# Order of weight conversion and projection evacuation in the ScalarE dense loop, and the place of the key duplication among the VectorE table steps

A Trainium2 kernel in raw Bass, reviewed for correctness before it was run.

## The reference

~~~python
import jax
import jax.numpy as jnp
from jax import lax
import numpy as np
D_MODEL = 1024
BATCH = 1
SEQ = 128
DEPTH = 2
DEC_BATCH = 1
DEC_SEQ = 256
PAST_LEN = 128
GRID_W = 64
HEAD_DIM = 64
ROPE_BASE = 10000.0
QBLOCK = 128
A_HEADS = 8
A_KV_HEADS = 2
WINDOW = 128
B_HEADS = 8
B_DK = 64
B_DV = 64
RET_CHUNK = 128
C_HEADS = 16
NB_ROWS = 8
NB_COLS = 16
D_FF = 2816
N_EXPERTS = 8
TOP_K = 2
D_FF_EXPERT = 2816
N_EVEN = (DEPTH + 1) // 2
N_ODD = DEPTH // 2
EPS = 1e-6
NEG = -1e30
A_Q = A_HEADS * HEAD_DIM
A_KV = A_KV_HEADS * HEAD_DIM
B_QK = B_HEADS * B_DK
B_V = B_HEADS * B_DV
IN_EVEN = A_Q + 2 * A_KV + 2 * B_QK + 2 * B_V
MIX_EVEN = A_Q + B_V
C_W = C_HEADS * HEAD_DIM
kernel_name = 'hybrid_diffusion_prefix_step'
def _rmsnorm(x, g):
    xf = x.astype(jnp.float32)
    y = xf * lax.rsqrt(jnp.mean(xf * xf, axis=-1, keepdims=True) + EPS)
    return (y * g.astype(jnp.float32)).astype(x.dtype)
def _adaln(cvec, w, b):
    m = (jax.nn.silu(cvec) @ w + b).reshape(-1, 1, 6 * D_MODEL)
    return jnp.split(m, 6, axis=-1)
def _modulate(h, shift, scale):
    return h * (1 + scale) + shift
def _rotate_half(x, ang):
    f = ang.shape[-1]
    xf = x.astype(jnp.float32)
    x1, x2 = xf[..., :f], xf[..., f:]
    cos = jnp.cos(ang)[:, None, :]
    sin = jnp.sin(ang)[:, None, :]
    return jnp.concatenate([x1 * cos - x2 * sin, x1 * sin + x2 * cos], axis=-1).astype(x.dtype)
def _rope2d(x):
    T = x.shape[1]
    half = HEAD_DIM // 2
    nf = half // 2
    t = jnp.arange(T)
    row = (t // GRID_W).astype(jnp.float32)
    col = (t % GRID_W).astype(jnp.float32)
    inv = ROPE_BASE ** (-jnp.arange(nf, dtype=jnp.float32) / nf)
    return jnp.concatenate([_rotate_half(x[..., :half], row[:, None] * inv),
                            _rotate_half(x[..., half:], col[:, None] * inv)], axis=-1)
def _softmax_sink(s, sink):
    if sink is None:
        return jax.nn.softmax(s, axis=-1)
    col = jnp.broadcast_to(sink, s.shape[:-1] + (1,))
    return jax.nn.softmax(jnp.concatenate([col, s], axis=-1), axis=-1)[..., 1:]
def _context_attention(q, k, v, sink):
    B, L, H, d = q.shape
    G = k.shape[2]
    rep = H // G
    nb = L // QBLOCK
    qb = q.reshape(B, nb, QBLOCK, G, rep, d).transpose(1, 0, 2, 3, 4, 5)
    sink_b = None if sink is None else sink.astype(jnp.float32).reshape(1, G, rep, 1, 1)
    def block(qblk):
        s = jnp.einsum('bqgrd,bkgd->bgrqk', qblk, k, preferred_element_type=jnp.float32) * d ** -0.5
        p = _softmax_sink(s, sink_b)
        return jnp.einsum('bgrqk,bkgd->bqgrd', p.astype(v.dtype), v)
    o = lax.map(block, qb)
    return o.transpose(1, 0, 2, 3, 4, 5).reshape(B, L, H * d)
def _window_attention(q, k, v, ck, cv, sink):
    B, T, H, d = q.shape
    G = k.shape[2]
    rep = H // G
    nb = T // QBLOCK
    Lc = ck.shape[1]
    def band(x):
        xp = jnp.pad(x, ((0, 0), (QBLOCK, QBLOCK), (0, 0), (0, 0))).reshape(B, nb + 2, QBLOCK, G, d)
        return jnp.concatenate([xp[:, :-2], xp[:, 1:-1], xp[:, 2:]], axis=2)
    kb, vb = band(k), band(v)
    qb = q.reshape(B, nb, QBLOCK, G, rep, d)
    scale = d ** -0.5
    s_loc = jnp.einsum('bnqgrd,bnkgd->bngrqk', qb, kb, preferred_element_type=jnp.float32) * scale
    s_ctx = jnp.einsum('bnqgrd,bkgd->bngrqk', qb, ck, preferred_element_type=jnp.float32) * scale
    n = jnp.arange(nb)[:, None, None]
    qpos = n * QBLOCK + jnp.arange(QBLOCK)[None, :, None]
    kpos = n * QBLOCK - QBLOCK + jnp.arange(3 * QBLOCK)[None, None, :]
    mask = (jnp.abs(kpos - qpos) <= WINDOW) & (kpos >= 0) & (kpos < T)
    s_loc = jnp.where(mask[None, :, None, None], s_loc, NEG)
    sink_b = sink.astype(jnp.float32).reshape(1, 1, G, rep, 1, 1)
    p = _softmax_sink(jnp.concatenate([s_ctx, s_loc], axis=-1), sink_b).astype(v.dtype)
    o = (jnp.einsum('bngrqk,bkgd->bnqgrd', p[..., :Lc], cv)
         + jnp.einsum('bngrqk,bnkgd->bnqgrd', p[..., Lc:], vb))
    return o.reshape(B, T, H * d)
def _retention_scan(q, k, v, log_g, s0):
    B, H, T, dk = q.shape
    dv = v.shape[-1]
    C = RET_CHUNK
    n = T // C
    idx = jnp.arange(C, dtype=jnp.float32)
    lg = log_g[:, None]
    q_dec = jnp.exp(lg * (idx + 1.0))[:, :, None]
    k_dec = jnp.exp(lg * (C - 1.0 - idx))[:, :, None]
    diff = idx[:, None] - idx[None, :]
    dmask = jnp.where(diff >= 0, jnp.exp(log_g[:, None, None] * jnp.maximum(diff, 0.0)), 0.0)
    chunk_dec = jnp.exp(log_g * C)[:, None, None]
    def chunks(x):
        return x.reshape(B, H, n, C, x.shape[-1]).transpose(2, 0, 1, 3, 4)
    def step(S, inp):
        qc, kc, vc = inp
        att = jnp.einsum('bhqd,bhkd->bhqk', qc, kc) * dmask
        o = jnp.einsum('bhqk,bhkv->bhqv', att, vc) + jnp.einsum('bhqd,bhdv->bhqv', qc * q_dec, S)
        S = S * chunk_dec + jnp.einsum('bhkd,bhkv->bhdv', kc * k_dec, vc)
        return S, o
    S, o = lax.scan(step, s0, (chunks(q), chunks(k), chunks(v)))
    return o.transpose(1, 2, 0, 3, 4).reshape(B, H, T, dv), S
def _retention_branch(qr, kr, vr, gr, lg_f, lg_b, s0f, s0b):
    B, L, _ = qr.shape
    def heads(x, dh):
        return x.reshape(B, L, B_HEADS, dh).transpose(0, 2, 1, 3).astype(jnp.float32)
    q = heads(qr, B_DK)
    k = heads(kr, B_DK) * B_DK ** -0.5
    v = heads(vr, B_DV)
    lf = jax.nn.log_sigmoid(lg_f.astype(jnp.float32))
    lb = jax.nn.log_sigmoid(lg_b.astype(jnp.float32))
    of, sf = _retention_scan(q, k, v, lf, s0f.astype(jnp.float32))
    ob, sb = _retention_scan(q[:, :, ::-1], k[:, :, ::-1], v[:, :, ::-1], lb, s0b.astype(jnp.float32))
    o = of + ob[:, :, ::-1]
    mu = jnp.mean(o, axis=-1, keepdims=True)
    var = jnp.mean(jnp.square(o - mu), axis=-1, keepdims=True)
    o = (o - mu) * lax.rsqrt(var + EPS)
    o = o.transpose(0, 2, 1, 3).reshape(B, L, B_V).astype(gr.dtype)
    return jax.nn.silu(gr) * o, sf.astype(qr.dtype), sb.astype(qr.dtype)
def _even_project(h, w_in):
    B, L, _ = h.shape
    sizes = [A_Q, A_KV, A_KV, B_QK, B_QK, B_V, B_V]
    offs = [int(o) for o in np.cumsum(sizes)[:-1]]
    qa, ka, va, qr, kr, vr, gr = jnp.split(h @ w_in, offs, axis=-1)
    qa = qa.reshape(B, L, A_HEADS, HEAD_DIM)
    ka = ka.reshape(B, L, A_KV_HEADS, HEAD_DIM)
    va = va.reshape(B, L, A_KV_HEADS, HEAD_DIM)
    return qa, ka, va, qr, kr, vr, gr
def _even_mixer_context(h, w_in, w_out, sink, lg_f, lg_b):
    B = h.shape[0]
    qa, ka, va, qr, kr, vr, gr = _even_project(h, w_in)
    oa = _context_attention(qa, ka, va, sink)
    zero = jnp.zeros((B, B_HEADS, B_DK, B_DV), jnp.float32)
    orr, sf, sb = _retention_branch(qr, kr, vr, gr, lg_f, lg_b, zero, zero)
    out = jnp.concatenate([oa, orr], axis=-1) @ w_out
    return out, ka, va, sf, sb
def _even_mixer_latent(h, ck, cv, s0f, s0b, w_in, w_out, sink, lg_f, lg_b):
    qa, ka, va, qr, kr, vr, gr = _even_project(h, w_in)
    oa = _window_attention(_rope2d(qa), _rope2d(ka), va, ck, cv, sink)
    orr, _, _ = _retention_branch(qr, kr, vr, gr, lg_f, lg_b, s0f, s0b)
    return jnp.concatenate([oa, orr], axis=-1) @ w_out
def _odd_project(h, w_qkv):
    B, L, _ = h.shape
    q, k, v = jnp.split(h @ w_qkv, 3, axis=-1)
    shp = (B, L, C_HEADS, HEAD_DIM)
    return q.reshape(shp), k.reshape(shp), v.reshape(shp)
def _odd_mixer_context(h, w_qkv, w_out):
    q, k, v = _odd_project(h, w_qkv)
    return _context_attention(q, k, v, None) @ w_out, k, v
def _neighborhood_attention(q, k, v, ck, cv, rpb):
    B, T, H, d = q.shape
    R = T // GRID_W
    WR = min(NB_ROWS, R)
    Lc = ck.shape[1]
    r = jnp.arange(R)
    krow = jnp.clip(r - WR // 2, 0, R - WR)[:, None] + jnp.arange(WR)[None, :]
    cq = jnp.arange(GRID_W)
    cstart = jnp.clip(cq - NB_COLS // 2, 0, GRID_W - NB_COLS)
    col_ok = (cq[None, :] >= cstart[:, None]) & (cq[None, :] < cstart[:, None] + NB_COLS)
    qg = q.reshape(B, R, GRID_W, H, d)
    kg = k.reshape(B, R, GRID_W, H, d)[:, krow]
    vg = v.reshape(B, R, GRID_W, H, d)[:, krow]
    scale = d ** -0.5
    s_nb = jnp.einsum('brqhd,brjkhd->brhqjk', qg, kg, preferred_element_type=jnp.float32) * scale
    dr = krow - r[:, None] + NB_ROWS - 1
    dc = jnp.clip(cq[None, :] - cq[:, None], 1 - NB_COLS, NB_COLS - 1) + NB_COLS - 1
    bias = rpb.astype(jnp.float32)[:, dr[:, None, :, None], dc[None, :, None, :]]
    s_nb = s_nb + bias.transpose(1, 0, 2, 3, 4)[None]
    s_nb = jnp.where(col_ok[:, None, :], s_nb, NEG).reshape(B, R, H, GRID_W, WR * GRID_W)
    s_ctx = jnp.einsum('brqhd,bkhd->brhqk', qg, ck, preferred_element_type=jnp.float32) * scale
    p = jax.nn.softmax(jnp.concatenate([s_ctx, s_nb], axis=-1), axis=-1).astype(v.dtype)
    p_nb = p[..., Lc:].reshape(B, R, H, GRID_W, WR, GRID_W)
    o = (jnp.einsum('brhqk,bkhd->brqhd', p[..., :Lc], cv)
         + jnp.einsum('brhqjk,brjkhd->brqhd', p_nb, vg))
    return o.reshape(B, T, H * d)
def _odd_mixer_latent(h, ck, cv, w_qkv, w_out, rpb):
    q, k, v = _odd_project(h, w_qkv)
    return _neighborhood_attention(q, k, v, ck, cv, rpb) @ w_out
def _swiglu(h, w_gu, w_down):
    g, u = jnp.split(h @ w_gu, 2, axis=-1)
    return (jax.nn.silu(g) * u) @ w_down
def _moe(h, w_router, w_gu, w_down):
    logits = jnp.einsum('bld,de->ble', h, w_router, preferred_element_type=jnp.float32)
    top_v, top_i = lax.top_k(logits, TOP_K)
    gates = jax.nn.softmax(top_v, axis=-1)
    comb = jnp.sum(jax.nn.one_hot(top_i, N_EXPERTS, dtype=jnp.float32) * gates[..., None], axis=-2)
    comb = comb.astype(h.dtype)
    out = jnp.zeros_like(h)
    for e in range(N_EXPERTS):
        out = out + comb[..., e:e + 1] * _swiglu(h, w_gu[e], w_down[e])
    return out
def setup_inputs(seed: int = 0) -> dict:
    key = jax.random.key(seed)
    ks = jax.random.split(key, 32)
    def nrm(i, shape, scale):
        return jax.random.normal(ks[i], shape, jnp.float32) * scale
    D = D_MODEL
    base = jnp.asarray(np.log(2.0 ** (5 + np.arange(B_HEADS)) - 1.0), jnp.float32)
    return {
        'x_prompt': nrm(0, (BATCH, SEQ, D), 1.0),
        'x_sample': nrm(1, (DEC_BATCH, DEC_SEQ, D), 1.0),
        'cache_a_k': nrm(2, (DEC_BATCH, N_EVEN, PAST_LEN, A_KV_HEADS, HEAD_DIM), 1.0),
        'cache_a_v': nrm(3, (DEC_BATCH, N_EVEN, PAST_LEN, A_KV_HEADS, HEAD_DIM), 1.0),
        'state_ret_fwd': nrm(4, (DEC_BATCH, N_EVEN, B_HEADS, B_DK, B_DV), 1.0),
        'state_ret_bwd': nrm(5, (DEC_BATCH, N_EVEN, B_HEADS, B_DK, B_DV), 1.0),
        'cache_c_k': nrm(6, (DEC_BATCH, N_ODD, PAST_LEN, C_HEADS, HEAD_DIM), 1.0),
        'cache_c_v': nrm(7, (DEC_BATCH, N_ODD, PAST_LEN, C_HEADS, HEAD_DIM), 1.0),
        'c': nrm(8, (DEC_BATCH, D), 1.0),
        'c_ctx': nrm(9, (D,), 1.0),
        'mod_w': nrm(10, (DEPTH, D, 6 * D), D ** -0.5),
        'mod_b': nrm(11, (DEPTH, 6 * D), 0.02),
        'norm1_g': 1.0 + nrm(12, (DEPTH, D), 0.02),
        'norm2_g': 1.0 + nrm(13, (DEPTH, D), 0.02),
        'final_g': 1.0 + nrm(14, (D,), 0.02),
        'ev_w_in': nrm(15, (N_EVEN, D, IN_EVEN), D ** -0.5),
        'ev_w_out': nrm(16, (N_EVEN, MIX_EVEN, D), MIX_EVEN ** -0.5),
        'ev_sink': nrm(17, (N_EVEN, A_HEADS), 0.5),
        'ev_ret_logit_fwd': base + nrm(18, (N_EVEN, B_HEADS), 0.1),
        'ev_ret_logit_bwd': base + nrm(19, (N_EVEN, B_HEADS), 0.1),
        'ev_ffn_w_gu': nrm(20, (N_EVEN, D, 2 * D_FF), D ** -0.5),
        'ev_ffn_w_down': nrm(21, (N_EVEN, D_FF, D), D_FF ** -0.5),
        'od_w_qkv': nrm(22, (N_ODD, D, 3 * C_W), D ** -0.5),
        'od_w_out': nrm(23, (N_ODD, C_W, D), C_W ** -0.5),
        'od_rpb': nrm(24, (N_ODD, C_HEADS, 2 * NB_ROWS - 1, 2 * NB_COLS - 1), 0.1),
        'od_w_router': nrm(25, (N_ODD, D, N_EXPERTS), D ** -0.5),
        'od_moe_w_gu': nrm(26, (N_ODD, N_EXPERTS, D, 2 * D_FF_EXPERT), D ** -0.5),
        'od_moe_w_down': nrm(27, (N_ODD, N_EXPERTS, D_FF_EXPERT, D), D_FF_EXPERT ** -0.5),
    }
def reference(x_prompt, x_sample, cache_a_k, cache_a_v, state_ret_fwd, state_ret_bwd, cache_c_k, cache_c_v,
              c, c_ctx, mod_w, mod_b, norm1_g, norm2_g, final_g, ev_w_in, ev_w_out, ev_sink,
              ev_ret_logit_fwd, ev_ret_logit_bwd, ev_ffn_w_gu, ev_ffn_w_down, od_w_qkv, od_w_out, od_rpb,
              od_w_router, od_moe_w_gu, od_moe_w_down):
    xp, xs = x_prompt, x_sample
    a_k, a_v, r_f, r_b, c_k, c_v = [], [], [], [], [], []
    for i in range(DEPTH):
        j = i // 2
        mp = _adaln(c_ctx, mod_w[i], mod_b[i])
        ms = _adaln(c, mod_w[i], mod_b[i])
        hp = _modulate(_rmsnorm(xp, norm1_g[i]), mp[0], mp[1])
        hs = _modulate(_rmsnorm(xs, norm1_g[i]), ms[0], ms[1])
        if i % 2 == 0:
            op, ka, va, sf, sb = _even_mixer_context(hp, ev_w_in[j], ev_w_out[j], ev_sink[j],
                                                     ev_ret_logit_fwd[j], ev_ret_logit_bwd[j])
            os_ = _even_mixer_latent(hs, cache_a_k[:, j], cache_a_v[:, j], state_ret_fwd[:, j],
                                     state_ret_bwd[:, j], ev_w_in[j], ev_w_out[j], ev_sink[j],
                                     ev_ret_logit_fwd[j], ev_ret_logit_bwd[j])
            a_k.append(ka)
            a_v.append(va)
            r_f.append(sf)
            r_b.append(sb)
        else:
            op, kc, vc = _odd_mixer_context(hp, od_w_qkv[j], od_w_out[j])
            os_ = _odd_mixer_latent(hs, cache_c_k[:, j], cache_c_v[:, j], od_w_qkv[j], od_w_out[j], od_rpb[j])
            c_k.append(kc)
            c_v.append(vc)
        xp = xp + mp[2] * op
        xs = xs + ms[2] * os_
        hp = _modulate(_rmsnorm(xp, norm2_g[i]), mp[3], mp[4])
        hs = _modulate(_rmsnorm(xs, norm2_g[i]), ms[3], ms[4])
        if i % 2 == 0:
            fp = _swiglu(hp, ev_ffn_w_gu[j], ev_ffn_w_down[j])
            fs = _swiglu(hs, ev_ffn_w_gu[j], ev_ffn_w_down[j])
        else:
            fp = _moe(hp, od_w_router[j], od_moe_w_gu[j], od_moe_w_down[j])
            fs = _moe(hs, od_w_router[j], od_moe_w_gu[j], od_moe_w_down[j])
        xp = xp + mp[5] * fp
        xs = xs + ms[5] * fs
    y_prompt = _rmsnorm(xp, final_g)
    y_sample = _rmsnorm(xs, final_g)
    new_a_k = jnp.stack(a_k, axis=1)
    new_a_v = jnp.stack(a_v, axis=1)
    new_ret_fwd = jnp.stack(r_f, axis=1)
    new_ret_bwd = jnp.stack(r_b, axis=1)
    new_c_k = jnp.stack(c_k, axis=1)
    new_c_v = jnp.stack(c_v, axis=1)
    return (y_prompt, y_sample, new_a_k, new_a_v, new_ret_fwd, new_ret_bwd, new_c_k, new_c_v)
_drawn_inputs = setup_inputs
def setup_inputs(seed=0):
    import zlib
    import numpy as np
    out = dict(_drawn_inputs(seed))
    spreads = {}
    factors = {'final_g': 7.888, 'ev_sink': 8.0, 'od_rpb': 3.055}
    for name, (base, spread) in spreads.items():
        noise = np.random.default_rng([zlib.crc32(name.encode()), seed]).standard_normal(out[name].shape)
        drawn = base * np.exp(spread * noise) if base else spread * noise
        out[name] = jnp.asarray(drawn.astype(out[name].dtype))
    for name, factor in factors.items():
        out[name] = (out[name] * factor).astype(out[name].dtype)
    return out
~~~

## The kernel before

This version passed the check below.

Parts that the change does not touch are left out, as marked.

~~~python
from contextlib import ExitStack
import numpy as np
import concourse.bass as bass
from concourse import mybir
F32 = mybir.dt.float32
F32R = mybir.dt.float32r
I32 = mybir.dt.int32
U32 = mybir.dt.uint32
ALU = mybir.AluOpType
ACT = mybir.ActivationFunctionType
AX = mybir.AxisListType.X
P = 128
D = 1024
KD = D // P
T = 3
DH = 64
GRID_W = 64
A_HEADS, A_KV_HEADS, B_HEADS, C_HEADS = 8, 2, 8, 16
A_Q, A_KV, B_W = A_HEADS * DH, A_KV_HEADS * DH, B_HEADS * DH
NB_ROWS, NB_COLS = 8, 16
C_W = C_HEADS * DH
IN_EVEN = A_Q + 2 * A_KV + 4 * B_W
O_QA, O_KA, O_VA = 0, A_Q, A_Q + A_KV
O_QR = O_VA + A_KV
O_KR, O_VR, O_GR = O_QR + B_W, O_QR + 2 * B_W, O_QR + 3 * B_W
FF = 2816
E = 8
EPS = 1e-6
NEG = -1e30
SCALE = DH ** -0.5
RAW = 6
HL = 3
BLK = 1024
SB = 4
FS = 512
NS = -(-FF // FS)
FF_PH = []
for _s in range(NS):
    for _g in range(2):
        _n = min(FS, FF - _s * FS)
        _j = FF_PH[-1][2] + FF_PH[-1][3] if FF_PH else 0
        FF_PH.append((_s, _g, _j, KD * _n // BLK, _s * FS, _n))
GB = FF_PH[-1][2] + FF_PH[-1][3]
DB = FF // P
EB = GB + DB
MOD_CH, MOD_STEP = 12, 3
B_MOD0 = 0
B_MOD1 = B_MOD0 + MOD_CH * SB
MOD_EARLY, MOD_PER = 2, 2
IN_BLOCKS = IN_EVEN * KD // BLK
B_OUT0 = B_MOD1 + MOD_CH * SB + IN_BLOCKS
N_MOD1, N_IN = [B_MOD1 + b for b in range(MOD_EARLY * SB)], []
while len(N_MOD1) + len(N_IN) < MOD_CH * SB + IN_BLOCKS:
    N_IN.append(B_MOD1 + len(N_MOD1) + len(N_IN))
    for _ in range(min(MOD_PER, MOD_CH * SB - len(N_MOD1))):
        N_MOD1.append(B_MOD1 + len(N_MOD1) + len(N_IN))
assert len(N_IN) == IN_BLOCKS and SB % MOD_PER == 0
B_FFN = B_OUT0 + 2 * SB
B_QKV = B_FFN + EB
B_OUT1 = B_QKV + 6 * SB
B_MOE = B_OUT1 + 2 * SB
assert IN_EVEN % 512 == 256 and EB % RAW == 0 and EB % HL == 0 and (MOD_STEP * SB) % RAW == 0
PADW = 127
DR = 7
CONSTS = {}
_at = 0
for _name, _n in (("ident", P), ("ones", P), ("before", P), ("slots", T * P), ("experts", E), ("sel", 4 * P),
                  ("ropec", 2 * DH), ("ropes", 2 * DH), ("mask0", 2 * 3 * P), ("ahead", P), ("behind", P),
                  ("is_ahead", P), ("is_behind", P), ("decay_at", 2 * P), ("kcol", 2), ("cmask", GRID_W)):
    CONSTS[_name] = (_at, _n)
    _at += _n
NCONST = _at
def constants():
# ... lines 74 to 81 left out
    put("slots", np.tile(np.arange(T * P), (P, 1)))
    put("experts", np.tile(np.arange(E), (P, 1)))
# ... lines 84 to 99 left out
    d = i[None, :] - i[:, None]
    put("ahead", np.maximum(d, 0))
    put("behind", np.maximum(-d, 0))
    put("is_ahead", d >= 0)
    put("is_behind", d <= 0)
    put("decay_at", np.tile(np.concatenate([i + 1, P - i]), (P, 1)))
# ... lines 106 to 112 left out
def build(nc, a, outs):
# ... lines 114 to 117 left out
    mods = nc.dram_tensor("mods_scratch", [4, 2 * MOD_CH * 512], F32).ap()
    padded = nc.dram_tensor("rpb_scratch", [C_HEADS * DR, PADW], F32).ap()
    with ExitStack() as ctx:
        def sem(name):
            return ctx.enter_context(nc.semaphore(name))
# ... lines 123 to 131 left out
        first = ctx.enter_context(nc.sbuf_tensor("first", [P, 8], F32))
# ... lines 133 to 135 left out
        rawb = sb("rawb", [P, RAW, BLK])
        whi = sb("whi", [P, HL, BLK], F32R)
        wlo = sb("wlo", [P, HL, BLK], F32R)
        hT_hi = sb("hT_hi", [P, KD, T * P], F32R)
        hT_lo = sb("hT_lo", [P, KD, T * P], F32R)
# ... lines 141 to 210 left out
        SS = sb("SS", [P, 2, 4, DH])
# ... lines 212 to 234 left out
        ps = ctx.enter_context(nc.psum_tensor("ps", [P, 8, 512], F32))
# ... lines 236 to 347 left out
        def slot_h(b):
            return (b if b < B_MOE else b - B_MOE) % HL
        def slot_r(b):
            return (b if b < B_MOE else b - B_MOE) % RAW
        def conv_hi(act, b, n=None, loads=None):
            s, r = slot_r(b), slot_h(b)
# ... lines 354 to 361 left out
        class Ahead:
            def __init__(self, eng, conv, start):
                self.eng, self.conv, self.b = eng, conv, start
            def to(self, end):
                while self.b < end:
                    self.conv(self.eng, self.b)
# ... lines 368 to 385 left out
        def chunks(numbers, ncols):
            out, at = [], 0
            for o in range(0, ncols, 512):
                n = min(512, ncols - o)
                k = KD * n // BLK
                out.append((numbers[at:at + k], o, n))
                at += k
            return out
        IN_CH = chunks(N_IN, IN_EVEN)
        QKV_CH = chunks(range(B_QKV, B_OUT1), 3 * C_W)
        OUT_CH = [chunks(range(B_OUT0, B_FFN), D), chunks(range(B_OUT1, B_MOE), D)]
# ... lines 397 to 402 left out
        BEFORE = [sum(b % RAW == s for b in range(B_MOE)) for s in range(RAW)]
# ... lines 404 to 408 left out
        G_END = {ph[2] + ph[3]: ph[0] for ph in FF_PH if ph[1] == 0}
        U_END = {ph[2] + ph[3]: ph[0] for ph in FF_PH if ph[1] == 1}
        TURN = {ph[2] + ph[3] - 1: ph[0] - 1 for ph in FF_PH if ph[1] == 0 and ph[0]}
        TURN[GB + 3] = NS - 1
        WIDTH = {ph[0]: ph[5] for ph in FF_PH}
        Y_LAST = 1
        SCATTER = {b: i for i, b in enumerate((4, 5, 6, 7, 9, 10))}
        OH_TURN = {GB + 5 + 2 * t: t for t in range(T)}
        ONE_HOT = GB + 10
        GATHER = {GB + 12: 0, GB + 14: 1}
# ... lines 419 to 426 left out
        GM_DONE = [0, T * len(IN_CH)]
        block = ctx.enter_context(nc.Block())
        @block.sync
        def _(sp):
# ... lines 431 to 436 left out
            def load_mod1(b):
                c, i = b // SB, b % SB
                load(N_MOD1[b], kn(mod_w[1])[:, 2 * i:2 * i + 2, 512 * c:512 * (c + 1)])
            def load_chunks(ch, w):
                for bs, o, n in ch:
                    rows = BLK // n
                    for i, b in enumerate(bs):
# ... lines 444 to 470 left out
            load_chunks(OUT_CH[1], w_out1[0])
            sp.wait_ge(lo_done, B_MOE + RAW)
            with sp.Fori(0, E) as e:
                load_ff(B_MOE, moe_gu[0, bass.ds(e, 1)].rearrange("e d n -> (e d) n"),
                        moe_down[0, bass.ds(e, 1)].rearrange("e d n -> (e d) n"), n0=e * EB + B_MOE)
        @block.gpsimd
        def _(pool):
# ... lines 478 to 597 left out
        def _(pe):
# ... lines 599 to 635 left out
            def mod1(b):
# ... lines 637 to 648 left out
                mm.then_inc(pe_used, 1)
            def dense(ch, base, gates=None):
                for c, (bs, o, n) in enumerate(ch):
                    if c == 1 and gates is not None:
                        pe.wait_ge(gate_ev, gates)
# ... lines 654 to 668 left out
            def attention(lay):
# ... lines 670 to 735 left out
                N = 6 * npair
# ... lines 737 to 874 left out
            def expert(nt, e):
# ... lines 876 to 881 left out
                def between(b):
# ... lines 883 to 892 left out
                    if b in GATHER:
                        pe.wait_ge(oht_ev, e * T + T)
                        pe.wait_ge(oh_v, e + 2)
                        gather(0, GATHER[b]).then_inc(ga_ps, ga_inc(nt, GATHER[b]))
                feed(nt, B_MOE, e * EB + B_MOE, e + 1, between)
                for t in range(nt - 1):
                    pe.wait_ge(y_lo, y_at(nt, e, t))
# ... lines 900 to 954 left out
                for k in range(KD):
                    mm = mm3(ps[:, t, 0:E], hT_hi[:, k, t * P:(t + 1) * P], hT_lo[:, k, t * P:(t + 1) * P],
                             wr_hi[:, k, :], wr_lo[:, k, :], k == 0, k == KD - 1)
                mm.then_inc(lo_ps, 1)
            pe.wait_ge(rt_v, 2)
            pe.wait_ge(gate_ev, 4)
            for t in range(T):
                for m in range(t + 1):
                    mm = nc.tensor.matmul(ps[:, 3 + t, 0:E], cst("before") if m == t else cst("ones"), msk[:, m, :],
                                          start=(m == 0), stop=(m == t))
            for m in range(T):
                mm = nc.tensor.matmul(ps[:, 6, 0:E], cst("ones"), msk[:, m, :], start=(m == 0), stop=(m == T - 1))
            mm.then_inc(pos_ps, 1)
            pe.wait_ge(routed, 1)
            pe.wait_ge(oh_v, 1)
            for half in range(2):
                gather(0, half).then_inc(ga_ps, 1)
            with pe.Fori(0, E) as e:
                n_tok = pe.value_load(counts[0:1, bass.ds(e, 1)], min_val=0, max_val=T * P)
                with pe.If(n_tok < P + 1):
                    expert(1, e)
                with pe.Else():
                    with pe.If(n_tok < 2 * P + 1):
                        expert(2, e)
                    with pe.Else():
                        expert(3, e)
                    pe.nop()
            for i in range(6):
                scatter_last(T, E, i)
        @block.scalar
        def _(act):
            chain = Chain(act, ach)
            def norm_stats(n):
                for t in range(T):
                    if n == 0 and t == 0:
                        act.wait_ge(x_in, 32)
                    elif n in (1, 2, 3):
                        act.wait_ge(x_upd, 6 * n - 4 + 2 * t if n == 2 else 6 * n - 2 + t)
                    elif n == 4:
                        act.wait_ge(x_upd, 18 + t + 1)
                    nc.scalar.activation(h[:, t, :], x[:, t, :], ACT.Square, accum_out=st[:, t:t + 1]).then_inc(nsq, 1)
                act.wait_ge(nms, n + 1)
                nc.scalar.activation(st[:, 6:9], st[:, 3:6], ACT.Sqrt).then_inc(nsd, 1)
            def split_rows(n):
                act.wait_ge(mg_v, n + 1)
                nc.scalar.activation(sel_r[:, :], cst("sel"), ACT.Copy)
                nc.scalar.activation(mr_hi[:, :], mrow[:, :], ACT.Copy).then_inc(mr_h, 1)
            def turn_in(n):
                for t in range(T):
                    for kh in range(2):
                        act.wait_ge(tin_ps, 6 * n + 2 * t + kh + 1)
                        nc.scalar.activation(hT_hi[:, 4 * kh:4 * kh + 4, t * P:(t + 1) * P],
                                             ps[:, (2 * t) % 4 + kh, :].rearrange("p (k n) -> p k n", n=P), ACT.Copy)\
                            .then_inc(tin_hi, 1)
            def norm(n, turn):
                norm_stats(n)
                turn_in(turn)
                act.wait_ge(gate_ps, n + 1)
                nc.scalar.activation(gate[:, :, :], ps[:, 4:8, :].rearrange("p (a b) n -> p a (b n)", a=2), ACT.Copy)\
                    .then_inc(gate_ev, 1)
            def mod1(b):
                ahead.to(N_MOD1[b] + 1 + HL)
                c = b // SB
                if b % SB == SB - 1:
                    act.wait_ge(pe_used, N_MOD1[b] + 1 + HL)
                    act.wait_ge(mod_out, 16 * (MOD_CH // MOD_STEP + (c if c >= MOD_EARLY else 0)))
                    nc.scalar.activation(mod_buf(c), ps[0:4, mod_bank(c), :], ACT.Copy).then_inc(mod_ev, 1)
            def dense(ch, base, proj, extra=None):
                for c, (bs, o, n) in enumerate(ch):
                    for b in bs:
                        ahead.to(min(b + 1 + HL, B_MOE))
                        if b == bs[-1] and proj is not None:
                            for t in range(T):
                                idx = T * c + t
                                act.wait_ge(pe_used, b + 1 + HL)
                                nc.scalar.activation(proj[:, t, o:o + n], ps[:, idx % 6, 0:n], ACT.Copy).then_inc(gm_ev, 1)
                        for m in mod_behind(b):
                            mod1(m)
                    if extra is not None:
                        extra(c)
            def tables(c):
                if c == 0:
                    act.wait_ge(tb_v, 1)
                    chain(nc.scalar.activation(lgt[:, :, :], lgt[:, :, :], ACT.Exp, scale=-1.0))
                    nc.scalar.activation(lgt[:, :, :], lgt[:, :, :], ACT.Ln, bias=1.0).then_inc(tb_a, 1)
                if c == 1:
                    act.wait_ge(tb_v, 2)
                if 1 <= c <= 2:
                    for hd in range(4 * (c - 1), 4 * c):
                        nc.scalar.activation(dm[:, hd, :], cst("ahead"), ACT.Exp, scale=logd[:, 1, hd:hd + 1])
                        nc.scalar.activation(dm2[:, hd, :], cst("behind"), ACT.Exp, scale=logd[:, 2, hd:hd + 1])
                if c != 3:
                    return
                for d in range(2):
                    for i in range(4):
                        nc.scalar.activation(dq[:, d, i, :], cst("decay_at")[:, d * P:(d + 1) * P], ACT.Exp,
                                             scale=logd[:, 0, 4 * d + i:4 * d + i + 1])
                nc.scalar.activation(cdec[:, :, :], logd[:, 0, :].rearrange("p (a b) -> p a b", a=2), ACT.Exp,
                                     scale=float(P))
                nc.scalar.activation(kdec[:, :, :], kdec[:, :, :], ACT.Exp).then_inc(tb_a, 1)
            def attention(lay):
                npair, u0, p0, m0 = (4, 0, 0, 0) if lay == 0 else (8, 24, 4, 12)
                def prep(i):
                    if lay == 1 or i % 2 == 0:
                        ki = i // 2 if lay == 0 else 2 + i
                        sl = ki % 2 if lay == 0 else i % 2
                        act.wait_ge(at_trk, ki + 1)
                        nc.scalar.activation(kT[:, sl, :], ps[:, 4, :], ACT.Copy).then_inc(at_kT, 1)
                    act.wait_ge(at_trq, p0 + i + 1)
                    nc.scalar.activation(qT[:, i % 2, :], ps[:, 5, 0:T * P], ACT.Copy).then_inc(at_qT, 1)
                def exps(n):
                    t, u, g = n % 6 // 2, n % 2, u0 + n
                    m = m0 + n // 2
                    w = P if t == 0 else 3 * P
                    act.wait_ge(at_m, g + 1)
                    if g >= 2:
                        act.wait_ge(at_pt, g - 1)
                    if u == 0 and m >= 3:
                        act.wait_ge(at_done, m - 2)
                    nc.scalar.activation(s_p[:, g % 2, 0:w], s_sc[:, g % 2, 0:w], ACT.Exp, bias=a_neg[:, m % 3, u:u + 1],
                                         accum_out=a_sum[:, m % 3, u:u + 1]).then_inc(at_e, 1)
                def evac(n):
                    g = u0 + n
                    w = P if n % 6 // 2 == 0 else 3 * P
                    act.wait_ge(at_pt, g + 1)
                    nc.scalar.activation(s_pT[:, g % 2, 0:w], ps[:, 2 + g % 2, 0:w], ACT.Copy).then_inc(at_ptev, 1)
                N = 6 * npair
                prep(0)
                for n in range(N + 2):
                    if n >= 2:
                        evac(n - 2)
                    if n < N:
                        exps(n)
                        if lay == 0 and n % 2 == 1:
                            m = n // 2
                            act.wait_ge(at_zs, m + 1)
                            nc.scalar.activation(a_es[:, m % 3, :], a_es[:, m % 3, :], ACT.Exp).then_inc(at_es, 1)
                    if n % 6 == 3 and n // 6 + 1 < npair:
                        prep(n // 6 + 1)
            def retention():
                act.wait_ge(u_ps, 3)
                for d, z in ((0, 0), (1, 2)):
                    nc.scalar.activation(up[:, d, :, :], ps[:, z, 0:4 * DH].rearrange("p (a b) -> p a b", b=DH), ACT.Copy)\
                        .then_inc(up_ev, 1)
                for i in range(4):
                    act.wait_ge(r_tr, i + 1)
                    nc.scalar.activation(rqT[:, i % 2, :], ps[:, 0, 0:T * P], ACT.Copy).then_inc(r_q, 1)
# ... lines 1102 to 1106 left out
            def feed(nt, b0, n0, u, conv, between=None):
# ... lines 1108 to 1111 left out
                for b in range(EB):
                    conv(b + HL)
                    if b in TURN:
                        s, n = TURN[b], WIDTH[TURN[b]]
# ... lines 1116 to 1120 left out
                    if b in G_END:
                        s, n = G_END[b], WIDTH[G_END[b]]
                        act.wait_ge(pe_used, b0 + b + HL if n0 is None else n0 + (b + HL))
                        for t in range(nt):
                            nc.scalar.activation(sg[:, t, 0:n], ps[:, t, 0:n], ACT.Silu).then_inc(sg_a, inc(t))
                    if between is not None:
                        between(b)
            def loop_conv(e):
                done = [HL]
                def to(end, next_too=False):
                    while done[0] < (end if next_too else min(end, EB)):
                        j = done[0]
                        conv_hi(act, B_MOE + j, e * EB + (B_MOE + j),
                                (e * (EB // RAW) + (BEFORE[j % RAW] + j // RAW + 1)) * 16)
                        done[0] += 1
                return to
            def gathered(t, half, n, inc):
                act.wait_ge(ga_ps, n)
                nc.scalar.activation(hT_hi[:, 4 * half:4 * half + 4, t * P:(t + 1) * P],
                                     ps[:, 6 + half, :].rearrange("p (k n) -> p k n", n=P), ACT.Copy).then_inc(ga_hi, inc)
            def take_y(nt, e, t):
                own = t >= 0
                act.wait_ge(pe_used, e * EB + (B_MOE + HL + (EB if own else 0)))
                b = down_bank(nt, t) if own else 4
                nc.scalar.activation(y_of(fT_hi, nt - 1 - t if own else 0),
                                     ps[:, b:b + 2, :].rearrange("p a n -> p (a n)"), ACT.Copy)\
                    .then_inc(y_hi, 1 if own else T + 1 - nt)
            def expert(nt, e):
# ... lines 1149 to 1151 left out
                def between(b):
# ... lines 1153 to 1159 left out
                    if b in GATHER:
                        half = GATHER[b]
                        gathered(0, half, e * 6 + (7 + half), ga_inc(nt, half))
                feed(nt, B_MOE, e * EB + B_MOE, e + 1, conv, between)
                for t in range(nt - 1):
                    take_y(nt, e, t)
                with act.If(e < E - 1):
                    conv(EB + HL, next_too=True)
            act.wait_ge(cc_t, 1)
            nc.scalar.activation(ccol[:, :], ps[:, 6, 0:16], ACT.Silu).then_inc(cc_silu, 1)
# ... lines 1170 to 1172 left out
            with act.Fori(0, MOD_CH // MOD_STEP) as it:
# ... lines 1174 to 1176 left out
                for c in range(MOD_STEP):
                    while j < min((c + 1) * SB + HL, MOD_STEP * SB):
                        conv(j)
                        j += 1
                    act.wait_ge(pe_used, it * (MOD_STEP * SB) + ((c + 1) * SB + HL))
                    if c == 0:
                        act.wait_ge(mst_free, it + 1)
                    nc.scalar.activation(mst[:, c, :], ps[0:4, c, :], ACT.Copy).then_inc(mod_ev, 1)
            ahead = Ahead(act, conv_hi, B_MOD1)
            for b in range(MOD_EARLY * SB):
                mod1(b)
# ... lines 1188 to 1197 left out
            norm(1, 2)
            feed(T, B_FFN, None, None, lambda end: ahead.to(min(B_FFN + end, B_MOE)))
            split_rows(2)
            ahead.to(B_QKV + HL)
            norm(2, 3)
            dense(QKV_CH, GM_DONE[1], proj1)
# ... lines 1204 to 1211 left out
            nc.scalar.activation(rt[:, 1, :], rt[:, 0, :], ACT.Exp).then_inc(rt_a, 1)
            act.wait_ge(pe_used, B_MOE + HL)
            for j in range(HL):
                conv_hi(act, B_MOE + j, None, (BEFORE[j] + 1) * 16)
            act.wait_ge(routed, 1)
            for half in range(2):
# ... lines 1218 to 1231 left out
        def _(dve):
            chain = Chain(dve, dch)
            def scale_rows(n):
                dve.wait_ge(g_in, 16 * (n + 1))
                dve.wait_ge(m_in, 96 * (n + 1))
                nc.vector.tensor_tensor(mrow[96:102, :], mrow[32:38, :], gbc[32:38, :], ALU.mult).then_inc(mg_v, 1)
            def split_rows(n):
                dve.wait_ge(mr_h, n + 1)
                nc.vector.tensor_tensor(mr_lo[:, :], mrow[:, :], mr_hi[:, :].bitcast(F32), ALU.subtract).then_inc(mr_l, 1)
            def norm_rows(n):
                dve.wait_ge(nsq, T * (n + 1))
                nc.vector.tensor_scalar(st[:, 3:6], st[:, 0:3], 1.0 / D, EPS, ALU.mult, ALU.add).then_inc(nms, 1)
                dve.wait_ge(nsd, n + 1)
                chain(nc.vector.reciprocal(st[:, 9:12], st[:, 6:9]))
                if n == 4:
                    dve.wait_ge(g_in, 16 * (n + 1))
                for t in range(T):
                    kind = min(t, 1)
                    if n < 4:
                        dve.wait_ge(bc_ps, 2 * n + kind + 1)
                    by = gbc[:, :] if n == 4 else ps[:, 4 * kind:4 * kind + 2, :].rearrange("p a n -> p (a n)")
                    ins = nc.vector.scalar_tensor_tensor(out=h[:, t, :], in0=x[:, t, :], scalar=st[:, 9 + t:10 + t],
                                                         in1=by, op0=ALU.mult, op1=ALU.mult)
                    if n == 4:
                        ins.then_inc(h_rows, 1)
                        continue
                    chain(ins)
                    nc.vector.tensor_tensor(h[:, t, :], h[:, t, :], ps[:, 4 * kind + 2:4 * kind + 4, :]
                                            .rearrange("p a n -> p (a n)"), ALU.add).then_inc(h_rows, 1)
            def turn_in(n):
                for t in range(T):
                    for kh in range(2):
                        dve.wait_ge(tin_hi, 6 * n + 2 * t + kh + 1)
                        sl = (slice(None), slice(4 * kh, 4 * kh + 4), slice(t * P, (t + 1) * P))
                        nc.vector.tensor_tensor(hT_lo[sl], ps[:, (2 * t) % 4 + kh, :].rearrange("p (k n) -> p k n", n=P),
                                                hT_hi[sl].bitcast(F32), ALU.subtract).then_inc(tin_lo, 1)
            def norm(n, turn):
                norm_rows(n)
                turn_in(turn)
            def dense(ch, extra=None):
                for c, (bs, o, n) in enumerate(ch):
                    for b in bs:
                        ahead.to(min((N_MOD1[mod_behind(b)[-1]] if mod_behind(b) else b) + 1 + HL, B_MOE))
                    if extra is not None:
                        extra(c)
            def residual(ch, n):
                dve.wait_ge(gate_ev, n + 1)
                for c, (bs, o, w) in enumerate(ch):
                    for t in range(T):
                        idx = T * c + t
                        dve.wait_ge(pe_used, bs[-1] + 1 + HL)
                        add_to_x(t, slice(o, o + w), ps[:, idx, 0:w])
            def add_to_x(t, cols, src):
                chain(nc.vector.tensor_tensor(tmp_w[:, t, cols], src, gate[:, min(t, 1), cols], ALU.mult))
                nc.vector.tensor_tensor(x[:, t, cols], x[:, t, cols], tmp_w[:, t, cols], ALU.add).then_inc(x_upd, 1)
            def tables(c):
                if c == 0:
                    dve.wait_ge(lg_in, 96)
                    dve.wait_ge(more_in, 16)
                    nc.vector.scalar_tensor_tensor(out=lgt[:, :, :], in0=lg[:, :, :], scalar=-1.0, in1=lg[:, :, :],
                                                   op0=ALU.mult, op1=ALU.max).then_inc(tb_v, 1)
                    chain(nc.vector.tensor_scalar(logd[:, :, :], lg[:, :, :], 0.0, None, ALU.min))
                if c == 1:
                    dve.wait_ge(tb_a, 1)
                    chain(nc.vector.tensor_tensor(logd[:, :, :], logd[:, :, :], lgt[:, :, :], ALU.subtract))
                    for d in range(2):
                        ins = nc.vector.tensor_scalar(kdec[:, d, :], logd[:, 1 + d, :], cst("kcol")[:, d:d + 1], None,
                                                      ALU.mult)
                    ins.then_inc(tb_v, 1)
                if c in (2, 3):
                    rotary(c - 1)
                if c != 4:
                    return
                double_keys()
                dve.wait_ge(tb_a, 2)
                def over_heads(name):
                    return cst(name).unsqueeze(1).to_broadcast([P, B_HEADS, P])
                chain(nc.vector.tensor_tensor(dm[:, :, :], dm[:, :, :], over_heads("is_ahead"), ALU.mult))
                chain(nc.vector.tensor_tensor(dm2[:, :, :], dm2[:, :, :], over_heads("is_behind"), ALU.mult))
                chain(nc.vector.tensor_tensor(dm[:, :, :], dm[:, :, :], dm2[:, :, :], ALU.add))
                chain(nc.vector.tensor_scalar(kdec[:, :, :], kdec[:, :, :], SCALE, None, ALU.mult))
                dve.wait_ge(kv_in, 48)
                chain(nc.vector.tensor_scalar(sinks[:, 1, :], sinks[:, 0, :], -1.0, None, ALU.mult))
            def rotary(t):
                dve.wait_ge(gm_ev, 2 * T)
                nh = (A_Q + A_KV) // DH
                v = proj0[:, t, 0:nh * DH].rearrange("p (n d) -> p n d", d=DH)
                cos = cst("ropec").rearrange("p (t d) -> p t d", t=2)[:, t - 1].unsqueeze(1).to_broadcast([P, nh, DH])
                chain(nc.vector.tensor_tensor(rot[:, 0, :].rearrange("p (n d) -> p n d", d=DH), v, cos, ALU.mult))
                v4 = proj0[:, t, 0:nh * DH].rearrange("p (n a b) -> p n a b", a=4, b=DH // 4)
                r4 = rot[:, 1, :].rearrange("p (n a b) -> p n a b", a=4, b=DH // 4)
                s4 = cst("ropes").rearrange("p (t a b) -> p t a b", t=2, a=4)[:, t - 1]
                for q in range(2):
                    sn = s4[:, q::2, :].unsqueeze(1).to_broadcast([P, nh, 2, DH // 4])
                    chain(nc.vector.tensor_tensor(r4[:, :, q::2, :], v4[:, :, 1 - q::2, :], sn, ALU.mult))
                nc.vector.tensor_tensor(proj0[:, t, 0:nh * DH], rot[:, 0, :], rot[:, 1, :], ALU.add).then_inc(rope_done, 1)
                dve.wait_ge(rope_done, t)
            def double_keys():
                dve.wait_ge(kv_in, 48)
                for c, src in enumerate((ck0[:, :], proj0[:, 1, O_KA:O_VA], proj0[:, 2, O_KA:O_VA], proj0[:, 0, O_KA:O_VA])):
                    s3 = src.rearrange("p (g d) -> p g d", g=2)
                    nc.vector.tensor_copy(kdup[:, c, :].rearrange("p (g u d) -> p g u d", g=2, u=2),
                                          s3.unsqueeze(2).to_broadcast([P, 2, 2, DH])).then_inc(kdup_v, 1)
            def attention(lay):
                npair, u0, m0 = (4, 0, 0) if lay == 0 else (8, 24, 12)
                proj = proj0 if lay == 0 else proj1
                def scaled(n):
                    i, t, u = n // 6, n % 6 // 2, n % 2
                    g, m = u0 + n, m0 + n // 2
                    w = P if t == 0 else 3 * P
                    dve.wait_ge(at_s, g + 1)
                    if g >= 2:
                        dve.wait_ge(at_e, g - 1)
                    if t == 0:
                        nc.vector.tensor_scalar(s_sc[:, g % 2, 0:w], ps[:, g % 2, 0:w], SCALE, None, ALU.mult)\
                            .then_inc(at_sc, 1)
                    else:
                        if lay == 1 and t == 1 and u == 0:
                            dve.wait_ge(bm_ok, i + 1)
                        mask = cst("mask0").rearrange("p (t n) -> p t n", t=2)[:, t - 1] if lay == 0 else \
                            bm[:, i % 2, t - 1, u, :]
                        nc.vector.scalar_tensor_tensor(out=s_sc[:, g % 2, :], in0=ps[:, g % 2, 0:w], scalar=SCALE,
                                                       in1=mask, op0=ALU.mult, op1=ALU.add).then_inc(at_sc, 1)
                    dve.wait_ge(at_sc, g + 1)
                    ins = nc.vector.reduce_max(a_neg[:, m % 3, u:u + 1], s_sc[:, g % 2, 0:w], AX, negate=True)
                    if lay == 0:
                        chain(ins)
                        hd = 2 * i + u
                        ins = nc.vector.tensor_tensor(a_neg[:, m % 3, u:u + 1], a_neg[:, m % 3, u:u + 1],
                                                      sinks[:, 1, hd:hd + 1], ALU.min)
                    ins.then_inc(at_m, 1)
                    if lay == 0 and u == 1:
                        dve.wait_ge(at_m, g + 1)
                        nc.vector.tensor_tensor(a_es[:, m % 3, :], a_neg[:, m % 3, :], sinks[:, 0, 2 * i:2 * i + 2],
                                                ALU.add).then_inc(at_zs, 1)
                def finish(k):
                    i, t, m = k // 3, k % 3, m0 + k
                    tot = a_sum[:, m % 3, :]
                    if lay == 0:
                        dve.wait_ge(at_es, k + 1)
                        chain(nc.vector.tensor_tensor(a_rec[:, m % 3, :], tot, a_es[:, m % 3, :], ALU.add))
                        tot = a_rec[:, m % 3, :]
                    dve.wait_ge(at_o, m + 1)
                    chain(nc.vector.reciprocal(a_rec[:, m % 3, :], tot))
# ... lines 1376 to 1379 left out
                N = 6 * npair
# ... lines 1381 to 1434 left out
            def feed(nt, n0, u, conv, between=None):
# ... lines 1436 to 1439 left out
                for b in range(EB):
                    conv(b + HL)
                    if b in TURN:
                        s, n = TURN[b], WIDTH[TURN[b]]
# ... lines 1444 to 1449 left out
                    if b in U_END:
                        s, n = U_END[b], WIDTH[U_END[b]]
                        dve.wait_ge(pe_used, n0 + (b + HL))
                        for t in range(nt):
                            dve.wait_ge(sg_a, at(T * s + t + 1))
# ... lines 1455 to 1458 left out
            def loop_conv(e):
                done = [HL]
                def to(end, next_too=False):
                    while done[0] < (end if next_too else min(end, EB)):
                        conv_lo(dve, B_MOE + done[0], e * EB + (B_MOE + done[0]))
                        done[0] += 1
                return to
            def one_hot(e):
                for m in range(T):
# ... lines 1468 to 1486 left out
            def expert(nt, e):
# ... lines 1488 to 1490 left out
                def between(b):
# ... lines 1492 to 1499 left out
                    if b in GATHER:
                        half = GATHER[b]
                        gathered(0, half, e * 6 + (7 + half), ga_inc(nt, half))
                feed(nt, e * EB + B_MOE, e + 1, conv, between)
                for t in range(nt - 1):
                    split_y(nt, e, t)
# ... lines 1506 to 1508 left out
                with dve.If(e < E - 1):
                    conv(EB + HL, next_too=True)
            def route():
                dve.wait_ge(wr_v, 1)
# ... lines 1513 to 1544 left out
            nc.vector.memset(first[:, 0:1], 0.0).then_inc(lo_done, RAW)
            nc.vector.memset(first[:, 1:2], 0.0).then_inc(pe_used, HL)
            nc.vector.memset(first[:, 2:3], 0.0).then_inc(mst_free, 1)
            nc.vector.memset(first[:, 3:4], 0.0).then_inc(mod_ev, MOD_STEP)
# ... lines 1549 to 1552 left out
            with dve.Fori(0, MOD_CH // MOD_STEP) as it:
                for j in range(MOD_STEP * SB):
                    conv_lo(dve, j, it * (MOD_STEP * SB) + j)
            ahead = Ahead(dve, conv_lo, B_MOD1)
            ahead.to(N_MOD1[MOD_EARLY * SB - 1] + 1 + HL)
            dve.wait_ge(ones_in, 48)
            scale_rows(0)
# ... lines 1560 to 1572 left out
            scale_rows(2)
            feed(T, B_FFN, None, lambda end: ahead.to(min(B_FFN + end, B_MOE)))
            split_rows(2)
            ahead.to(B_QKV + HL)
            dve.wait_ge(gate_ev, 2)
            for t in range(T):
                for half in range(2):
                    dve.wait_ge(pe_used, B_FFN + EB + HL)
                    add_to_x(t, slice(512 * half, 512 * (half + 1)), ps[:, 2 * t + half, :])
            norm(2, 3)
# ... lines 1583 to 1592 left out
            one_hot(0)
            for j in range(HL):
                conv_lo(dve, B_MOE + j)
            for half in range(2):
                gathered(0, half, half + 1, 1)
# ... lines 1598 to 1612 left out
            for t in range(T):
                chain(nc.vector.tensor_tensor(acc[:, t, :], acc[:, t, :], gate[:, min(t, 1), :], ALU.mult))
                nc.vector.tensor_tensor(x[:, t, :], x[:, t, :], acc[:, t, :], ALU.add).then_inc(x_upd, 1)
            norm_rows(4)
_INS = ['x_prompt', 'x_sample', 'cache_a_k', 'cache_a_v', 'state_ret_fwd', 'state_ret_bwd', 'cache_c_k',
# ... lines 1618 to 1620 left out
_OUTS = [(1, 128, 1024), (1, 256, 1024), (1, 1, 128, 2, 64), (1, 1, 128, 2, 64), (1, 1, 8, 64, 64),
         (1, 1, 8, 64, 64), (1, 1, 128, 16, 64), (1, 1, 128, 16, 64)]
def kernel(**inputs):
# ... lines 1624 to 1631 left out
    for name, a in arrays.items():
        args.append(nc.dram_tensor(name, a.shape, mybir.dt.from_np(a.dtype), kind="ExternalInput").ap())
    outs = [nc.dram_tensor(f"out_{i}", shape, F32, kind="ExternalOutput").ap() for i, shape in enumerate(_OUTS)]
# ... lines 1635 to 1638 left out
~~~

## The change

ScalarE now copies a finished projection chunk out of PSUM before it converts the weight block that goes into the slot just freed, so the results reach their readers and the banks come free sooner. After the last block of a dense phase it leaves the next look-ahead conversion to the following phase, so attention can start at once. VectorE duplicates the keys right after the second rotary step, one chunk earlier, so that `kdup` is ready well before PE transposes it.

~~~diff
--- before.py
+++ after.py
@@ -1021,14 +1021,16 @@
                     nc.scalar.activation(mod_buf(c), ps[0:4, mod_bank(c), :], ACT.Copy).then_inc(mod_ev, 1)
             def dense(ch, base, proj, extra=None):
                 for c, (bs, o, n) in enumerate(ch):
                     for b in bs:
-                        ahead.to(min(b + 1 + HL, B_MOE))
+                        ahead.to(min(b + HL, B_MOE))
                         if b == bs[-1] and proj is not None:
                             for t in range(T):
                                 idx = T * c + t
                                 act.wait_ge(pe_used, b + 1 + HL)
                                 nc.scalar.activation(proj[:, t, o:o + n], ps[:, idx % 6, 0:n], ACT.Copy).then_inc(gm_ev, 1)
+                        if b != ch[-1][0][-1]:
+                            ahead.to(min(b + 1 + HL, B_MOE))
                         for m in mod_behind(b):
                             mod1(m)
                     if extra is not None:
                         extra(c)
@@ -1299,11 +1301,12 @@
                                                       ALU.mult)
                     ins.then_inc(tb_v, 1)
                 if c in (2, 3):
                     rotary(c - 1)
+                if c == 3:
+                    double_keys()
                 if c != 4:
                     return
-                double_keys()
                 dve.wait_ge(tb_a, 2)
                 def over_heads(name):
                     return cst(name).unsqueeze(1).to_broadcast([P, B_HEADS, P])
                 chain(nc.vector.tensor_tensor(dm[:, :, :], dm[:, :, :], over_heads("is_ahead"), ALU.mult))
~~~

## The check

The check is the build for the chip, then a run in the instruction-level simulator with its race detector on. The run must end, and the outputs must be finite and agree with the reference within bounds. The ways it can end:

A. it passes
B. a data race: two accesses to the same memory (SBUF, PSUM or DRAM) that nothing orders, a PSUM bank conflict among them
C. a semaphore race: a wait that different increments can meet, or an increment or clear that is not ordered with a wait and can change what the wait sees
D. deadlock or hang: instructions wait on each other for ever, whether the build finds the cycle, the simulator stops, or the run times out
E. NaN or inf turns up in an output or on the way
F. wrong values: finite, but they differ from the reference by more than the check allows
G. a read of memory that was never written or still holds another tile's data, or an access out of bounds
H. the build refuses the kernel: no space, an operand or instruction that the hardware rules do not allow, or a check of the builder such as low-precision accumulation
I. the chip stops the program with an error

## The review, before the run

**Block numbers.** `B_MOD1` = 48. There are 48 mod blocks and 22 input blocks, so `B_OUT0` = 118. Two mod blocks follow each of the first 20 input blocks. The last two input blocks, 116 and 117, form chunk 5 and have none behind them. Further on, `EB` = 66, `B_FFN` = 126, `B_QKV` = 192, `B_OUT1` = 216 and `B_MOE` = 224.

**Reordering inside a phase.** `pe_used` starts at `HL` = 3, so `pe_used >= b+1+HL` means block b has been consumed. Converting block b+3 overwrites b's slot and needs the same event. Evacuating first therefore adds no circular wait. The PSUM reads keep their `pe_used` wait and their `gm_ev` increments, 3 per chunk. Safe.

**Mod blocks.** `mod1(m)` still runs `ahead.to(N_MOD1[b] + 1 + HL)`, so ScalarE catches up wherever mod blocks follow.

**`double_keys` at c == 3.** `rotary(1)` ran at c == 2 and `rotary(2)` has just run.
- `rotary` waits `gm_ev >= 2 * T`, so columns 0..1023 of `proj0`, which include the keys, are evacuated for all three tiles.
- It ends with `dve.wait_ge(rope_done, t)`, so the rotated keys have landed.
- The cached keys are covered by `dve.wait_ge(kv_in, 48)`.
- `kdup_v` still rises by 4 in the same order.

An alias of `kdup` in the hidden allocations is the only residue.

**Last block of a phase (least trust).** ScalarE now has `if b != ch[-1][0][-1]:` around the second `ahead.to`. VectorE's `dense` is unchanged and still runs `ahead.to(... b) + 1 + HL` on every block, the last included.

At b = 117:
- ScalarE runs `ahead.to(120)`, which makes 119 its last converted block. It evacuates, skips the second call, has no mod blocks, and `tables(5)` does nothing.
- VectorE runs `ahead.to(121)`, so it issues `conv_lo` for block 120. The low part is raw minus the rounded `whi`, so it must wait for ScalarE's `conv_hi(120)`. The exact wait is in hidden lines, but without it the slot would hold block 117.

Nothing visible makes ScalarE convert block 120 before attention. Its `attention` is shown whole and never calls `ahead`. `prep(0)` can pass, since PE has `kdup`. Then `exps(0)` stops at `act.wait_ge(at_m, g + 1)`. `at_m` is raised by VectorE's `scaled(0)`, which follows VectorE's `dense` in program order.

VectorE is inside `dense`, waiting for high block 120. ScalarE waits for `at_m`, and converts block 120 only in the next dense phase. PE soon stalls too. Each engine runs its own stream in order and meets the others only through semaphores (the Trainium skill, "Trainium Architecture — The Big Picture"), so nothing breaks the cycle.

The only rescue would be a hidden `ahead.to(B_OUT0 + HL)` between ScalarE's `dense(IN_CH ...)` and `attention(0)`. It would have been a no-op before the change, because the old loop already ended at 121. The visible `ahead.to(B_QKV + HL)` is different: `feed` ends one block short on both engines, so both carry that call.

**Same pattern later.**
- Output phase 0, b = 125: ScalarE stops at end 128 and VectorE wants 129. `norm(1, 2)` on ScalarE waits for `x_upd`, which VectorE's `residual` raises after its `dense`.
- QKV, b = 215: 218 against 219, before `attention(1)`.
- Output phase 1 is safe, because both ends are capped at `B_MOE` = 224.

**Other classes.** No operand shape, dtype or allocation changes. The arithmetic is unchanged, and no new unordered access is visible. The build has no new reason to refuse.

Chances: A 6%, B 3%, C 1%, D 87%, E 0.5%, F 1%, G 1%, H 0.5%, I 0%.

Forecast: D.

## The result

The version deadlocked.

~~~text
DeadlockException: Deadlock detected!
simulate(): machine quiescent with 45 timeline(s) still parked — deadlock:
  core 0 I-10323: parked on DeviceAcquire { device: Engine { engine: Activation, component: WAIT_STAGE }, role: OTHER, parts: DeviceParts { mask: 65535, mode: 0 } }
  core 0 I-10323: parked on SemWait { wait: SyncWait { sync_type: semaphore, id: 151, ant_name: Some("at_m"), wait_mode: sem_ge_imm, wait_value: Some(1), wait_reg: None }, receive_overhead_ns: 8 }
  core 0 I-10325: parked on DeviceAcquire { device: Engine { engine: Activation, component: WAIT_STAGE }, role: OTHER, parts: DeviceParts { mask: 65535, mode: 0 } }
  core 0 I-10327: parked on DeviceAcquire { device: Engine { engine: Activation, component: WAIT_STAGE }, role: OTHER, parts: DeviceParts { mask: 65535, mode: 0 } }
  core 0 I-10329: parked on DeviceAcquire { device: Engine { engine: Activation, component: WAIT_STAGE }, role: OTHER, parts: DeviceParts { mask: 65535, mode: 0 } }
  core 0 I-10331: parked on DeviceAcquire { device: Engine { engine: Activation, component: WAIT_STAGE }, role: OTHER, parts: DeviceParts { mask: 65535, mode: 0 } }
  core 0 I-1240: parked on SemWait { wait: SyncWait { sync_type: semaphore, id: 167, ant_name: Some("up_ev"), wait_mode: sem_ge_imm, wait_value: Some(2), wait_reg: None }, receive_overhead_ns: 8 }
  core 0 I-13138: parked on SemWait { wait: SyncWait { sync_type: semaphore, id: 106, ant_name: Some("hi_done"), wait_mode: sem_ge_imm, wait_value: Some(121), wait_reg: None }, receive_overhead_ns: 7 }
  core 0 I-13140: parked on DeviceAcquire { device: Engine { engine: DVE, component: WAIT_STAGE }, role: OTHER, parts: DeviceParts { mask: 65535, mode: 0 } }
  core 0 I-13142: parked on DeviceAcquire { device: Engine { engine: DVE, component: WAIT_STAGE }, role: OTHER, parts: DeviceParts { mask: 65535, mode: 0 } }
  core 0 I-13144: parked on DeviceAcquire { device: Engine { engine: DVE, component: WAIT_STAGE }, role: OTHER, parts: DeviceParts { mask: 65535, mode: 0 } }
  core 0 I-13146: parked on DeviceAcquire { device: Engine { engine: DVE, component: WAIT_STAGE }, role: OTHER, parts: DeviceParts { mask: 65535, mode: 0 } }
  core 0 I-13148: parked on DeviceAcquire { device: Engine { engine: DVE, component: WAIT_STAGE }, role: OTHER, parts: DeviceParts { mask: 65535, mode: 0 } }
  core 0 I-13150: parked on DeviceAcquire { device: Engine { engine: DVE, component: WAIT_STAGE }, role: OTHER, parts: DeviceParts { mask: 65535, mode: 0 } }
[cut]
~~~

## The repair

A later version passed the same check. Against the failing version:

~~~diff
--- before.py
+++ after.py
@@ -1022,20 +1022,19 @@
             def dense(ch, base, proj, extra=None):
                 for c, (bs, o, n) in enumerate(ch):
                     for b in bs:
                         ahead.to(min(b + HL, B_MOE))
                         if b == bs[-1] and proj is not None:
                             for t in range(T):
                                 idx = T * c + t
                                 act.wait_ge(pe_used, b + 1 + HL)
                                 nc.scalar.activation(proj[:, t, o:o + n], ps[:, idx % 6, 0:n], ACT.Copy).then_inc(gm_ev, 1)
-                        if b != ch[-1][0][-1]:
-                            ahead.to(min(b + 1 + HL, B_MOE))
+                        ahead.to(min(b + 1 + HL, B_MOE))
                         for m in mod_behind(b):
                             mod1(m)
                     if extra is not None:
                         extra(c)
             def tables(c):
                 if c == 0:
                     act.wait_ge(tb_v, 1)
                     chain(nc.scalar.activation(lgt[:, :, :], lgt[:, :, :], ACT.Exp, scale=-1.0))
                     nc.scalar.activation(lgt[:, :, :], lgt[:, :, :], ACT.Ln, bias=1.0).then_inc(tb_a, 1)
~~~

## Why

**The lines.** The ScalarE `dense` now guards its look-ahead with `if b != ch[-1][0][-1]:`. The VectorE `dense` was not changed. On every block it still runs `ahead.to(min((N_MOD1[mod_behind(b)[-1]] if mod_behind(b) else b) + 1 + HL, B_MOE))`. After the last block of a dense phase the two engines therefore stop at different blocks, except in output phase 1, where both ends are capped at `B_MOE`.

**The numbers.**
- `B_MOD1` is 48. With 48 mod blocks and 22 input blocks, `B_OUT0` is 118.
- Two mod blocks follow each of the first 20 input blocks. The last two input blocks are 116 and 117, with no mod blocks behind them.
- On ScalarE, block 116 ends with `ahead.to(120)`. Block 117 asks for `117 + HL` = 120, which adds nothing, and the guard skips the second call. The last block it has converted is 119, that is, 120 blocks counted from zero.
- On VectorE, block 117 asks for end 121, so it goes on to block 120.

The tool shows a wait for `hi_done` with `wait_value: Some(121)`. That is one more than the 120 blocks ScalarE has converted. The body of `conv_lo` is left out, but the value fits one `hi_done` increment per block.

**The cycle, in code order.**
- On VectorE, the low conversion of block 120 lies inside `dense`, before `attention`. The `at_m` increments are in `scaled`, so they come after it.
- On ScalarE, `attention(0)` comes after `dense(IN_CH ...)` (the calls are in lines left out; the printed waits agree with this order). `exps(0)` there has `act.wait_ge(at_m, g + 1)` with g = 0, which matches the printed wait for `at_m` >= 1. The next visible `ahead.to` that would convert block 120 is in the following dense phase, after attention.

So VectorE waits for a conversion that ScalarE issues only after its `at_m` wait. ScalarE waits for a maximum that VectorE computes only after its `hi_done` wait. Neither can move.

The wait for `up_ev` >= 2 fits as a follower. ScalarE's `retention` raises `up_ev`, and ScalarE is parked.

**The repair.** It removes the guard and runs `ahead.to(min(b + 1 + HL, B_MOE))` for every block. ScalarE then converts block 120 before it leaves `dense`, `hi_done` can reach 121, and both engines end the phase at the same block. This cures the cycle; no wait was loosened.

The failing version and the repaired one share the rest of the change: the earlier `ahead.to(min(b + HL, B_MOE))`, the evacuation ahead of the next conversion, and `double_keys()` at `c == 3`. The repaired version passed with all of them, so none of them causes the deadlock by itself. The guard leaves a block unconverted because the first call now stops at `b + HL`.

**Not settled.** The run stopped at the first phase boundary. The same arithmetic gives 128 against 129 at block 125 and 218 against 219 at block 215, but those places were not reached (not run). The printed text does not name the engine of I-1240, and the engine of I-13138 is inferred from the DVE entries numbered just after it. The alternative of also shortening VectorE's look-ahead by one block is not run.

## On a chip

A chip would be expected to hang too (not run): each engine executes its own stream in order, and the two waits can never be met. This rests on the code and on the Trainium skill, "Debugging Trainium Hangs", which names an unsatisfiable set of semaphore waits as a cause of kernel-level hangs.

## The review in hindsight

The review was right, and named the wait that the tool then printed. The deciding step was to compare the two engines' end points at the last block of the phase: "ScalarE runs `ahead.to(120)`, which makes 119 its last converted block" against "VectorE runs `ahead.to(121)`, so it issues `conv_lo` for block 120". It then placed both blocked waits in program order, with `at_m` raised only after VectorE's `dense` and the missing conversion coming only after ScalarE's attention.

It also named the one thing that could have saved the version, a left-out `ahead.to(B_OUT0 + HL)` before `attention(0)`, and gave a reason to doubt it: before the change such a call would have done nothing. The run confirms that no such call intervened.

The places it marked safe, the evacuation order and the earlier `double_keys`, stayed in the version that passed. The later boundaries it listed were not reached by the failing run.

## What to carry to other kernels

When one engine's look-ahead loop is shortened or deferred, compute the last item it produces at each phase end and compare it with the last item its partner on another engine asks for there. A shortfall of one item on the producer's side is a deadlock when the producer, before it makes that item, waits for something that the consumer issues only after it. Check the last trip separately, because trips in the middle make up the lag and hide it. Moving work later within one trip was harmless here; moving it past the phase boundary was not.
